# A change to a kernel

A Trainium2 kernel in raw Bass. Each change is traced through the code before it is run; then its result is given, and at the end why.

## The inputs

From the reference program:

~~~python
D_MODEL = 1024
BATCH = 1
SEQ = 512
DEPTH = 2
MEM_TOKENS = 256
GRID_W = 64
A_HEADS = 4
A_HEAD_DIM = D_MODEL // 8
A_WIDTH = A_HEADS * A_HEAD_DIM
A_CONV = 5
A_CHUNK = 128
B_HEADS = 8
B_HEAD_DIM = D_MODEL // 16
B_WIDTH = B_HEADS * B_HEAD_DIM
NA_ROWS = 8
NA_COLS = 16
C_HEADS = 8
C_HEAD_DIM = D_MODEL // 16
C_WIDTH = C_HEADS * 2 * C_HEAD_DIM
Q_BLOCK = 128
X_HEADS = 4
X_HEAD_DIM = D_MODEL // X_HEADS
FFN_HIDDEN = -(-8 * D_MODEL // (3 * 256)) * 256
ROPE_THETA = 10000.0
LN_EPS = 1e-5
DEEPNORM_ALPHA = (2 * DEPTH) ** 0.25
DEEPNORM_BETA = (8 * DEPTH) ** -0.25
N_EVEN = (DEPTH + 1) // 2
N_ODD = DEPTH // 2
EVEN_IN = 4 * A_WIDTH + 4 * A_HEADS + 3 * B_WIDTH
STATE_NEG = -1e30
HALF = D_MODEL // 2
HGRN_HEADS = 4
HGRN_DIM = HALF // HGRN_HEADS
HGRN_CHUNK = 64
FOX_HEADS = 8
FOX_DIM = HALF // FOX_HEADS
LRU_WIDTH = HALF
LRU_BLOCKS = 8
LRU_BLOCK_DIM = LRU_WIDTH // LRU_BLOCKS
LRU_C = 8.0
CONV_WIDTH = 4
SB_HEADS = 8
SB_DIM = HALF // SB_HEADS
EPS = 1e-5
def setup_inputs(seed=0):
    out = dict(first_inputs(seed))
    for name, value in second_inputs(seed + 1).items():
        if name != "x":
            out[name + "_2"] = value
    return out
def setup_inputs(seed=0):
    import zlib
    import numpy as np
    out = dict(_drawn_inputs(seed))
    spreads = {}
    factors = {'even_rpb': 25.489,
     'odd_lambda': 8.0,
     'odd_subln_g': 8.0,
     'ev_fox_bf_2': 64.0,
     'hgrn_lb_2': 5.585,
     'ev_hgrn_norm_g_2': 33.103,
     'od_conv_b_2': 3.782,
     'od_gate_a_b_2': 63.76,
     'od_gate_x_b_2': 22.004}
    for name, (base, spread) in spreads.items():
        noise = np.random.default_rng([zlib.crc32(name.encode()), seed]).standard_normal(out[name].shape)
        drawn = base * np.exp(spread * noise) if base else spread * noise
        out[name] = __import__('jax').numpy.asarray(drawn.astype(out[name].dtype))
    for name, factor in factors.items():
        out[name] = (out[name] * factor).astype(out[name].dtype)
    return out
~~~

## The kernel

This version passes the check below. Parts that the changes do not touch are left out, as marked.

~~~python
from contextlib import ExitStack
import numpy as np
import concourse.bass as bass
from concourse import mybir
F32 = mybir.dt.float32
F32R = mybir.dt.float32r
ALU = mybir.AluOpType
ACT = mybir.ActivationFunctionType
AX_X = mybir.AxisListType.X
P = 128
D = 1024
S = 512
NT = S // P
KD = D // P
MEM = 256
MT = MEM // P
FF = 2816
NF = FF // P
# ... lines 19 to 32 left out
def build(nc, a, out, stages):
    with ExitStack() as ctx:
        sems = {}
        def sem(name):
            sems[name] = ctx.enter_context(nc.semaphore(name))
            return sems[name]
# ... lines 39 to 48 left out
        def place(name, region, off, shape, dt=F32):
# ... lines 50 to 53 left out
            limit = {"X": at["W"], "W": at["raw"], "small": END}.get(region, END)
            assert start + size <= limit, (name, start + size - limit)
            return nc.alloc_sbuf_tensor_at(name, shape, dt, offset=start)
        class Area:
            def __init__(self, region, off=0):
                self.region, self.off = region, off
# ... lines 60 to 82 left out
        rsum = small("rsum", [P, 64])
        rec = small("rec", [P, 64])
        scol = small("scol", [P, 64])
        eps_col = small("eps_col", [P, 1])
        one_col = small("one_col", [P, 1])
        PS = ctx.enter_context(nc.psum_tensor("PS", [P, 8, 512], F32))
# ... lines 89 to 162 left out
        d_p = w("d_p", [P, 3, 2, 512])
        d_a = w("d_a", [P, 3, 512])
        w = Area("W", 4 * (8 * S + 8 * S + NT * D + NT * D))
        d_sq = w("d_sq", [P, 2, 512])
        d_pt = w("d_pt", [P, 2, 512])
# ... lines 168 to 215 left out
        l_a = place("l_a", "W", 4 * (8 + 4 + 4) * S, [P, 4, S])
        w = Area("W", 4 * (8 + 4 + 4 + 4) * S)
        s_pos = w("s_pos", [P, 4, 512])
        s_c = w("s_c", [P, 2, 513])
        s_p = w("s_p", [P, 3, 512])
        s_pt = w("s_pt", [P, 2, 512])
        s_zero = w("s_zero", [P, 512])
        assert w.off <= 4 * (8 + 4 + 4 + 4 + 4 + 4 + 4 + 2) * S
        panel_loaded = [sem(f"panel_loaded{i}") for i in range(NB)]
        panel_hi = sem("panel_hi")
        panel_hi_act = sem("panel_hi_act")
        panel_split = sem("panel_split")
        panel_lo_dve = sem("panel_lo_dve")
        panel_used = sem("panel_used")
        phase = {e: sem(f"phase_{e}") for e in ("pe", "act", "dve")}
        par_loaded = sem("par_loaded")
        x_loaded = [sem(f"x_loaded{t}") for t in range(NT)]
        proj_ready = sem("proj_ready")
        evac_act = sem("evac_act")
        evac_dve = sem("evac_dve")
        evac_gates = sem("evac_gates")
        act_step = sem("act_step")
        dve_step = sem("dve_step")
        act_out = sem("act_out")
        dve_out = sem("dve_out")
        y_ready = sem("y_ready")
        mean_ready = sem("mean_ready")
        var_ready = sem("var_ready")
        std_ready = sem("std_ready")
        row_ready = sem("row_ready")
        turned = sem("turned")
        hi_ready = sem("hi_ready")
        lo_ready = sem("lo_ready")
        s_ready = sem("s_ready")
        stat_ready = sem("stat_ready")
        exp_done = sem("exp_done")
# ... lines 252 to 257 stand in the diff
        stored = sem("stored")
        counts = {}
        def count(name, n=1):
            counts[name] = counts.get(name, 0) + n
            return counts[name]
        extra = {}
        def S_(name):
            if name not in extra:
                extra[name] = sem(name)
            return extra[name]
        panels = []
        panel_done = []
        def cols(wt, c0, n, k0=0, nk=KD):
            assert nk * n == PANEL
            panels.append(wt[k0 * P:(k0 + nk) * P, c0:c0 + n].rearrange("(k p) c -> p k c", p=P))
        class Job:
            def __init__(self, kind, eng, name, i):
                self.kind, self.eng, self.name, self.i = kind, eng, name, i
                self.slots = 2 if kind in ("R", "GU") else 1
                self.panels = {"T": 1, "TM": 1, "X": 0}.get(kind, 2)
        def t_jobs(kind, wt, c0, n, eng, name):
            jobs = []
            for i in range(n // 256):
                cols(wt, c0 + 256 * i, 256)
                jobs.append(Job(kind, eng, name, 2 * i))
            return jobs
        def r_jobs(kind, wt, c0, n, eng, name):
            jobs = []
            for i in range(n // 512):
                cols(wt, c0 + 512 * i, 512, 0, 4)
                cols(wt, c0 + 512 * i, 512, 4, 4)
                jobs.append(Job(kind, eng, name, i))
            return jobs
        def plan(jobs, nslots, owner):
            s = 0
            for j in jobs:
                if j.slots == 2 and s % nslots == nslots - 1:
# ... lines 295 to 297 left out
                j.ready = count("proj_ready")
                j.done = (j.eng, count("evac_" + j.eng))
                for _ in range(j.panels - 1):
                    panel_done.append((panel_used, count("panel_used")))
                if j.panels:
                    panel_done.append((proj_ready, j.ready))
# ... lines 304 to 307 left out
        def down(wt, nk):
            for i in range(nk // 2):
                cols(wt, 0, 1024, 2 * i, 2)
        def plan_down(nk):
            for _ in range(nk // 2 - 1):
                panel_done.append((panel_used, count("panel_used")))
            panel_done.append((y_ready, count("y_ready", NT)))
# ... lines 315 to 317 left out
        for st in stages:
            nslots, nk = 4, KD
            if st[0] == "even":
                W = a["even_w_in"]
# ... lines 322 to 326 left out
                second = t_jobs("T", W, 2832, 256, "dve", "bk")
                second[0].i = 2
                jobs += second + r_jobs("R", W, 3088, 512, "dve", "bv") + [Job("X", "gates", "cols", 0)]
# ... lines 330 to 338 left out
            elif st[0] == "ffn":
                up, dn = st[1]
                jobs = []
                for i in range(FF // 256):
                    cols(up, 256 * i, 256)
                    cols(up, FF + 256 * i, 256)
                    jobs.append(Job("GU", "dve", "gu", 2 * i))
                nk = NF
            elif st[0] == "odd":
                W = a["odd_w_in"]
# ... lines 349 to 351 left out
            elif st[0] == "hgrn":
                W = a["ev_w_in_2"]
# ... lines 354 to 358 left out
            else:
                W = a["od_w_in_2"]
# ... lines 361 to 369 left out
            program.append((st, jobs))
            last_panel.append(len(panels) + nk // 2 - 1)
            pool_at.append(len(panels) + (3 if st[0] == "odd" else 2))
            down(dn, nk)
            plan_down(nk)
# ... lines 375 to 383 left out
            def step(ins):
                n[0] += 1
                ins.then_inc(s, 1)
                eng.wait_ge(s, n[0])
            return step
        used = [0]
        def next_panel(pe, n=1):
            first = used[0]
# ... lines 392 to 396 left out
            return [(whi[k % NB], wlo[k % NB]) for k in range(first, first + n)]
# ... lines 398 to 401 left out
        def pe_projections(pe, jobs, after=None, extra_job=None, between=None):
# ... lines 403 to 478 left out
        def act_turn(act, dst_hi, k0, blocks, bank, t, gain=1.0):
            n_turn["act"] += 1
            act.wait_ge(turned, n_turn["act"])
            for b in range(0, blocks, 4):
                m = act.activation(dst_hi[:, k0 + b:k0 + b + 4, 128 * t:128 * t + 128],
                                   PS[:, bank + b // 4, :].rearrange("p (k c) -> p k c", k=4), ACT.Copy, scale=gain)
# ... lines 485 to 517 left out
        def act_cut(act, n):
# ... lines 519 to 521 left out
            for q in range(2):
                cs = slice(1024 * q, 1024 * q + 1024)
                act.activation(whi[b][:, cs], raw[b][:, cs], ACT.Copy).then_inc(panel_hi_act, 1)
        n_ln = {"pe": 0, "act": 0, "dve": 0}
        def pe_block_out(pe, order, lh, ll, nk, head):
# ... lines 527 to 530 left out
            for i in range(nk // 2 - 3):
# ... lines 532 to 542 left out
            def add(i, t):
                ts = slice(128 * t, 128 * t + 128)
                h, lo = three[i]
                for c in range(2):
                    for k in range(2):
                        cs = slice(1024 * k + 512 * c, 1024 * k + 512 * c + 512)
                        kk = nk - 6 + 2 * i + k
# ... lines 550 to 604 left out
        def dve_block_out(dve, step, head, ln_loaded):
# ... lines 606 to 620 left out
            def finish(t):
                dve.wait_ge(std_ready, base + t + 1)
                step(dve.reciprocal(rstd[:, t:t + 1], std[:, t:t + 1]))
# ... lines 624 to 635 left out
            if not head:
                finish(2)
            centre(3)
            if head:
                dve_cut(dve, last + 2)
                finish(2)
            finish(3)
            if head:
                head(dve, lambda: (dve_turn(dve, xT_hi, xT_lo, 0, KD, 4, 2), dve_turn(dve, xT_hi, xT_lo, 0, KD, 6, 3)))
        def pe_rows(pe, row, blocks, stored):
            for t in range(NT):
                pe.wait_ge(o_out, stored(t))
                pe_turn(pe, row[:, t, :], blocks, 2 * t)
        def act_rows(act, k0, blocks):
            for t in range(NT):
                act_turn(act, xT_hi, k0, blocks, 2 * t, t)
        def dve_rows(dve, k0, blocks):
            for t in range(NT):
                dve_turn(dve, xT_hi, xT_lo, k0, blocks, 2 * t, t)
        def load_next(act):
            if at_stage[0] + 1 < len(code):
                code[at_stage[0] + 1]["act_load"](act)
        at_stage = [0]
        loads = {}
        def load(act, name, dst, src):
            s = name.rstrip("0123456789") + "_loaded"
            loads[name] = (S_(s), count(s, 16))
            act.dma_start(dst, src).then_inc(S_(s), 16)
        def evacuations(eng, me, jobs, f, after=lambda j: None):
            done = {"act": evac_act, "dve": evac_dve}[me]
            for j in jobs:
                if j.eng == me:
                    eng.wait_ge(proj_ready, j.ready)
                    f(j).then_inc(done, 1)
                    after(j)
        class Units:
# ... lines 672 to 681 stand in the diff
                count("groups", self.groups)
            def ps(self, u):
                return self.s_banks[u % len(self.s_banks)]
            def ptb(self, u):
                return self.pt_banks[u % 2]
            def ob(self, u):
                return self.o_banks[self.group(u) % len(self.o_banks)]
        def pe_units(pe, A, scores, values, weights_ready, scored=0, free_banks=lambda u: None):
            nS = len(A.s_banks)
            opened = set()
            for i in range(A.n + A.lag + 1):
                for u in range(i, min(i + A.together, A.n) if i % A.together == 0 else i):
                    if u < scored:
                        continue
                    if u >= nS:
                        pe.wait_ge(A.s_free, A.u0 + u - nS + 1)
                    for m in scores(u, A.ps(u)):
                        m.then_inc(s_ready, 1)
                if A.lag <= i < A.n + A.lag:
                    u = i - A.lag
# ... lines 702 to 714 stand in the diff
                        if g >= len(A.o_banks):
                            pe.wait_ge(o_out, A.g0 + g - len(A.o_banks) + 1)
                    c0, dv = values(u, 0)[1:]
                    for k in range(A.nk(u)):
                        v = values(u, k)[0]
                        m = pe.matmul(PS[:, A.ob(u), c0:c0 + dv], A.pt(u)[:, 128 * k:128 * k + 128], v,
                                      start=k == 0, stop=k == A.nk(u) - 1, skip_group_check=True)
                    m.then_inc(pv_done, 1)
        def act_units(act, A, exps, more=lambda u: None, begun=0):
# ... lines 724 to 751 stand in the diff
        def softmax_exp(act, A, u, src, scale, width, p):
            act.wait_ge(stat_ready, A.u0 + u + 1)
            if u >= 3:
                act.wait_ge(pt_psum, A.u0 + u - 2)
            act.activation(p[:, 0:width], src, ACT.Exp, bias=nmx[:, u:u + 1], scale=scale,
                           accum_out=rsum[:, u:u + 1]).then_inc(exp_done, 1)
        stage_no = {"cross": 0, "ffn": 0}
        def stage_cross(st, jobs):
            l = st[1]
            mem = a["mem"]
            A = Units(NT * 4, lambda u: MT, [0, 1, 2, 3], [4, 5], [6, 7], lambda u: u // 2, exp_done,
                      lambda u: c_p[:, u % 3, :], lambda u: c_pt[:, u % 2, :], lambda u: u % 2 == 1)
            def act_load(act):
                load(act, f"mem{l}", mem_row[:, :, :], mem.rearrange("(t p) d -> p t d", p=P))
            nk_ = len(jobs) - 4
            early, late, q_jobs = jobs[0:nk_ - 3], jobs[nk_ - 3:nk_], jobs[nk_:]
            def memory_pe(pe):
                pe.wait_ge(*loads[f"mem{l}"])
                first = n_turn["pe"] - NT
                for t in range(MT):
                    pe.wait_ge(lo_ready, first + t + 1)
                    pe_turn(pe, mem_row[:, t, :], KD, 2 * t)
            def memory_act(act):
                for t in range(MT):
                    act_turn(act, memT_hi, 0, KD, 2 * t, t)
            def memory_dve(dve):
                for t in range(MT):
                    dve_turn(dve, memT_hi, memT_lo, 0, KD, 2 * t, t)
            def head_pe(pe, turns):
                pe.wait_ge(lo_ready, n_turn["pe"])
                pe_projections(pe, early)
                turns()
            def evac_kv(act, jobs):
                def evac(j):
                    if j.name == "k":
                        for c in range(2):
                            m = act.activation(c_kT[:, j.i + c, :], PS[:, 2 * j.slot[0] + c, 0:MEM], ACT.Copy)
                        return m
                    for t in range(MT):
                        m = act.activation(c_v[:, t, 512 * j.i:512 * j.i + 512], PS[:, 2 * j.slot[0] + t, :], ACT.Copy)
# ... lines 792 to 800 left out
            def act(act, step):
# ... lines 802 to 806 left out
                def evac(j):
                    for c in range(2):
                        m = act.activation(c_qT[:, j.i + c, :], PS[:, 2 * j.slot[0] + c, :], ACT.Copy, scale=1.0 / 16)
# ... lines 810 to 818 left out
            def dve(dve, step):
# ... lines 820 to 822 left out
                def stat(u):
                    dve.wait_ge(s_ready, A.u0 + u + 1)
                    dve.tensor_reduce(nmx[:, u:u + 1], PS[:, A.ps(u), 0:MEM], AX_X, ALU.max, negate=True)\
                        .then_inc(stat_ready, 1)
                def store(g, bank):
                    step(dve.reciprocal(rec[:, 2 * g:2 * g + 2], rsum[:, 2 * g:2 * g + 2]))
# ... lines 829 to 834 left out
            def pe(pe):
# ... lines 836 to 849 left out
                pe_units(pe, A, scores, values, lambda u: (exp_done, A.u0 + u + 1))
# ... lines 851 to 854 left out
        def stage_ffn(st, jobs):
            n0 = counts.get("ffn_tiles", 0)
            count("ffn_tiles", NF)
            sil_ready, h_ready, hhi_ready = S_("silu_ready"), S_("hidden_ready"), S_("hidden_hi_ready")
            def act(act, step):
                for j in jobs:
# ... lines 861 to 867 left out
                    for c in range(2):
                        i = j.i + c
                        act.wait_ge(h_ready, n0 + i + 1)
                        act.activation(h_hi[:, i, :], htmp[:, i % 2, :], ACT.Copy).then_inc(hhi_ready, 1)
# ... lines 872 to 892 left out
        def stage_even(st, jobs):
# ... lines 894 to 904 left out
            G = {n: S_(n) for n in names}
# ... lines 906 to 918 left out
            def broadcast_rows(act, j):
                h, d = j // 2, j % 2
                act.dma_start(rb(j), rows_dram[h, d:4:2, :].partition_broadcast(P)).then_inc(S_(f"rows_in{j % 7}"), 16)
            def load_table(act, h):
                act.dma_start(rtab(h), a["rpb"][h]).then_inc(S_(f"rtab_loaded{h % 4}"), 16)
            def act(act, step):
# ... lines 925 to 935 left out
                def evac(j):
                    s = j.slot[0]
                    if j.name in ("q", "k"):
                        for c in range(2):
# ... lines 940 to 944 left out
                            act.activation(a_qk[:, i, :], PS[:, 2 * s + c, :], ACT.Copy, scale=pcol("conv_w", 16 + i, 1))
                            m = act.activation(a_pre[:, i % 4, 2:2 + S], PS[:, 2 * s + c, :], ACT.Copy)
                            if c == 0:
                                m.then_inc(G["pre_ready"], 1)
                            silu_due.append(i)
                        return m
                    if j.name == "v":
                        for t in range(NT):
                            m = act.activation(a_v[:, t, :, 0:128], PS[:, 2 * j.slot[t // 2] + t % 2, :]
                                               .rearrange("p (h d) -> p h d", h=4), ACT.Copy)
                        return m
                    if j.name == "o":
                        while silu_due:
# ... lines 958 to 961 left out
                    for c in range(2):
                        m = act.activation(b_qT[:, j.i + c, :], PS[:, 2 * s + c, :], ACT.Copy, scale=0.125)
                    return m
                def row_exponentials(j):
# ... lines 966 to 979 left out
                    act.activation(mcol[:, :, :, :, :].rearrange("p a b c d -> p (a b c d)"), PS[:, 2 * cols.slot[0], 0:96],
                                   ACT.Copy).then_inc(evac_gates, 1)
# ... lines 982 to 989 left out
                def keys(j):
# ... lines 991 to 994 left out
                    for c in range(NT):
                        m = act.activation(m_kp[:, chunk(c)], PS[:, kq_bank(h) + 1, chunk(c)], ACT.Copy,
                                           scale=mcol[:, 2, d, c, h:h + 1])
                    m.then_inc(G["m_kps"], 1)
                def divide(j):
# ... lines 1000 to 1003 left out
                    for c in range(NT):
                        dst = a_row[:, c, 128 * h:128 * h + 128] if d == 0 else m_out[:, chunk(c)]
                        m = act.activation(dst, PS[:, num_bank(j) + c // 2, 129 * (c % 2):129 * (c % 2) + 128], ACT.Copy,
# ... lines 1007 to 1031 left out
                def exps(u):
                    if u == 2:
                        divide(7)
                    if u in (8, 16):
                        act.wait_ge(stat_ready, A.u0 + u)
# ... lines 1037 to 1042 left out
            def dve(dve, step):
# ... lines 1044 to 1085 left out
                for d in range(2):
                    rev = (lambda ap: ap) if d == 0 else (lambda ap: ap[:, ::-1])
                    first = slice(0, S, 128) if d == 0 else slice(127, S, 128)
# ... lines 1089 to 1091 left out
                    step(dve.memset(t_[:, first], 0.0))
# ... lines 1093 to 1118 left out
                def denominators(j):
# ... lines 1120 to 1129 left out
                    dve.reciprocal(m_rec(j), scol[:, 0:4]).then_inc(G["m_den"], 1)
# ... lines 1131 to 1137 left out
                for j in range(8):
                    h, d = j // 2, j % 2
                    dve.wait_ge(S_(f"rows_in{j % 7}"), 16 * (j // 7 + 1))
# ... lines 1141 to 1167 left out
                def window(h):
                    dve.wait_ge(S_(f"rtab_loaded{h % 4}"), 16 * (h // 4 + 1))
                    step(dve.tensor_tensor(rtab(h), rtab(h), winmask[:, :].unsqueeze(1).to_broadcast([P, 16, 64]), ALU.add))
                def stat(u):
# ... lines 1172 to 1178 left out
                    dve.wait_ge(s_ready, A.u0 + u + 1)
                    if u >= 2:
                        dve.wait_ge(exp_done, A.u0 + u - 1)
# ... lines 1182 to 1185 left out
                def store(g, bank):
                    step(dve.reciprocal(rec[:, 8 * g:8 * g + 8].rearrange("p (a b) -> p a b", a=4),
                                        rsum[:, 0:32].rearrange("p (a t b) -> p a t b", a=4, t=NT)[:, :, g, :]))
# ... lines 1189 to 1195 left out
            def pe(pe):
# ... lines 1197 to 1216 left out
                def prepare(j):
# ... lines 1218 to 1233 left out
                        m = pe.matmul(PS[:, 4 + c // 2, 129 * (c % 2):129 * (c % 2) + 129], m_kp[:, chunk(c)],
                                      a_v[:, c, h, :], start=True, stop=True, skip_group_check=True)
                    m.then_inc(G["m_kv"], 1)
                def scores(u):
                    h, t = head_of(u), tile_of(u)
                    half = slice(64 * (h % 2), 64 * (h % 2) + 64)
                    return pe.matmul(PS[:, A.ps(u), :], b_qT[half, h // 2, chunk(t)], b_kT[half, h // 2, :],
                                     start=True, stop=True, skip_group_check=True)
                prepare(0)
                for j in range(8):
                    h, d = j // 2, j % 2
                    if j < 7:
                        prepare(j + 1)
                    else:
                        pe.wait_ge(G["m_out"], 6)
                        for u in range(2):
                            scores(u).then_inc(s_ready, 1)
                    pe.wait_ge(G["m_sm"], j + 1)
                    if j >= 2:
                        pe.wait_ge(G["m_out"], j - 1)
                    for n, c in enumerate(orders[d]):
                        o = PS[:, num_bank(j) + c // 2, 129 * (c % 2):129 * (c % 2) + 129]
                        m = pe.matmul(o, e_of(j)[:, chunk(c)], a_v[:, c, h, :], start=True, stop=n == 0, skip_group_check=True)
                        if n > 0:
                            m = pe.matmul(o, qs_of(j)[:, chunk(c)], state_of(j)[:, c, :], start=False, stop=True,
                                          skip_group_check=True)
                    m.then_inc(G["m_num"], 1)
                def free_banks(u):
                    if u == 0:
                        pe.wait_ge(G["m_st"], 8)
                        pe.wait_ge(G["m_out"], 8)
                def values(u, k):
                    h = head_of(u)
                    return b_v[:, k, 64 * h:64 * h + 64], 64 * h, 64
                pe_units(pe, A, lambda u, bank: [scores(u)], values, lambda u: (exp_done, A.u0 + u + 1), 2, free_banks)
                pe_rows(pe, a_row, KD, lambda t: A.g0 + t + 1)
# ... lines 1270 to 1282 stand in the diff
                load(act, "rope", d_cs[:, :, :], a["rope"])
            def act(act, step):
                act.wait_ge(lam_in, 1)
                act.activation(scol[:, 18:20], scol[:, 16:18], ACT.Exp).then_inc(lam_exp, 1)
                for j in rope_jobs:
                    act.wait_ge(proj_ready, j.ready)
                    for c in range(2):
                        n = j.i + c + (8 if j.name == "k" else 0)
                        if n >= 2:
                            act.wait_ge(swap_read, n - 1)
                        for p in range(0, P, 32):
                            m = act.activation(d_sw[p ^ 32:(p ^ 32) + 32, n % 2, :], PS[p:p + 32, 2 * j.slot[0] + c, :], ACT.Copy,
                                               scale=0.125 if j.name == "q" else 1.0)
                        m.then_inc(swapped, 1)
                def evac(j):
                    for t in range(NT):
                        m = act.activation(d_v[:, t, 512 * j.i:512 * j.i + 512], PS[:, 2 * j.slot[t // 2] + t % 2, :], ACT.Copy)
                    return m
                evacuations(act, "act", jobs[:-1], evac)
                def exps(u):
                    act.wait_ge(stat_ready, A.u0 + u + 1)
                    if u >= 3:
                        act.wait_ge(p_ready, u - 2)
                    for c in range(2):
                        n = 2 * (u % 2) + c
                        m = act.activation(d_p[:, u % 3, c, :], PS[:, n, :], ACT.Exp, bias=nmx[:, 2 * (u % 32) + c:2 * (u % 32) + c + 1],
                                           accum_out=rsum[:, 2 * u + c:2 * u + c + 1])
                    m.then_inc(exp_done, 1)
                def squares(u):
                    g = (u - 2) // 4
                    if u < 5 or u % 4 != 1:
                        return
                    act.wait_ge(pv_done, A.u0 + 4 * g + 4)
                    if g >= 2:
                        act.wait_ge(sq_in, g - 1)
                    act.activation(d_sq[:, g % 2, :], PS[:, A.ob(4 * g), :], ACT.Square).then_inc(sq_done, 1)
                for u in range(2):
                    exps(u)
                evacuations(act, "act", jobs[-1:], evac)
                act_units(act, A, exps, squares, begun=2)
                squares(A.n + 1)
                load_next(act)
                for t in range(NT):
                    act_turn(act, xT_hi, 0, KD, 2 * t, t, gain)
            def dve(dve, step):
                lv = pcol("lam").rearrange("p (a b d) -> p a b d", a=2, b=2)
                step(dve.tensor_tensor(lam_tmp, lv[:, :, 0, :], lv[:, :, 1, :], ALU.mult))
                dve.tensor_reduce(scol[:, 16:18], lam_tmp, AX_X, ALU.add).then_inc(lam_in, 1)
                dve.wait_ge(lam_exp, 1)
                step(dve.tensor_tensor(scol[:, 20:21], scol[:, 19:20], scol[:, 18:19], ALU.subtract))
                step(dve.tensor_scalar(scol[:, 21:22], scol[:, 20:21], -LAM_INIT, None, ALU.add))
                step(dve.tensor_scalar(gain, pcol("subln_g"), 1.0 - LAM_INIT, None, ALU.mult))
                dve.memset(rec[:, 16:20], -0.5)
                dve.wait_ge(*loads["rope"])
                def evac(j):
                    for c in range(2):
                        n = j.i + c + (8 if j.name == "k" else 0)
                        dst = (d_qT if j.name == "q" else d_kT)[:, j.i + c, :]
                        dve.wait_ge(swapped, n + 1)
                        step(dve.scalar_tensor_tensor(out=dst, in0=PS[:, 2 * j.slot[0] + c, :],
                                                      scalar=0.125 if j.name == "q" else 1.0,
                                                      in1=d_cs[:, 0, :], op0=ALU.mult, op1=ALU.mult))
                        dve.tensor_tensor(d_tmp[:, 0, :], d_sw[:, n % 2, :], d_cs[:, 1, :], ALU.mult).then_inc(swap_read, 1)
                        dve.wait_ge(swap_read, n + 1)
                        m = dve.tensor_tensor(dst, dst, d_tmp[:, 0, :], ALU.add)
                        if c == 0:
# ... lines 1349 to 1373 stand in the diff
                    dve.wait_ge(sq_done, g + 1)
                    dve.tensor_reduce(ms, heads(d_sq[:, g % 2, :]), AX_X, ALU.add).then_inc(sq_in, 1)
                    step(dve.scalar_tensor_tensor(out=rstd_, in0=s0, scalar=EPS, in1=s0, op0=ALU.mult, op1=ALU.mult))
                    dve.wait_ge(sq_in, g + 1)
                    dve.scalar_tensor_tensor(out=ms, in0=ms, scalar=1.0 / 128, in1=rstd_, op0=ALU.mult, op1=ALU.add)\
                        .then_inc(rms_in, 1)
                def store(g, bank):
                    rstd_ = rms_cols(g)[1]
                    if g == A.groups - 1:
                        dve_turn(dve, xT_hi, xT_lo, 0, KD, 0, 0, gain)
                    dve.wait_ge(rms_root, g + 1)
                    return dve.tensor_tensor(heads(d_row[:, g // 2, 512 * (g % 2):512 * (g % 2) + 512]), heads(PS[:, bank, :]),
                                             rstd_.unsqueeze(2).to_broadcast([P, 4, 128]), ALU.mult)
                dve_units(dve, A, stat, store, mean_squares)
# ... lines 1388 to 1397 stand in the diff
                    t, h = u // 8, u % 8
                    for c in range(2):
                        half = slice(64 * c, 64 * c + 64)
                        m = pe.matmul(PS[:, bank + c, :], d_qT[half, h, chunk(t)], d_kT[half, h, :],
                                      start=True, stop=True, skip_group_check=True)
                    return [m]
                def values(u, k):
                    h = u % 8
                    return d_v[:, k, 128 * h:128 * h + 128], 128 * (h % 4), 128
                def first_scores():
                    pe.wait_ge(evac_dve, rope_jobs[-1].done[1])
                    pe.wait_ge(evac_act, jobs[-2].done[1])
                    for u in range(2):
                        for m in scores(u, A.ps(u)):
                            m.then_inc(s_ready, 1)
                def free_banks(u):
                    if u == 0:
                        pe.wait_ge(evac_act, jobs[-1].done[1])
                pe_projections(pe, rest(jobs), between=first_scores)
                pe_units(pe, A, scores, values, lambda u: (p_ready, u + 1), 2, free_banks)
                pe_rows(pe, d_row, KD, lambda t: A.g0 + 2 * t + 2)
            return {"act_load": act_load, "act": act, "dve": dve, "pe": pe, "pool": pool}
        def stage_hgrn(st, jobs):
            A = Units(8 * NT, lambda u: u // 8 + 1, [0, 1, 2, 3], [4, 5], [6, 7], lambda u: u // 8, stat_ready,
                      lambda u: f_p[:, u % 3, :], lambda u: f_pt[:, u % 2, :], lambda u: u % 8 == 7)
            A.together = 2
            names = ["f_cut", "f_sum", "f_read", "f_abs", "f_ln", "f_bc", "f_bc_read",
                     "lb_in", "lb_exp", "lb_done", "g_lf", "g_scan", "g_din", "g_exp", "g_ops", "g_sc", "g_msk", "g_cpy",
                     "g_inter", "g_kht", "g_khc", "g_kv", "g_st", "g_store", "gq_in", "gq_done", "gs_in", "g_rms", "g_norm"]
            G = {n: S_(n) for n in names}
            chunk = lambda c: slice(128 * c, 128 * c + 128)
            NL = 8
            EX = [(h, l) for h in range(4) for l in (NL + 1, 1, 2, 3, 4, NL, 5, 6, 7)]
            at_ex = {x: i for i, x in enumerate(EX)}
            PRE = 12
            kept = [g_row[:, t, o:o + 512] for o in (512, 0) for t in range(NT)] + [f_c0[:, i, :] for i in range(4)]
            kept_of = dict(zip([(0, l) for l in (1, 2, 3, 4, 5, 6, 7, NL + 1, NL)] + [(1, NL + 1), (1, 1), (1, 2)], kept))
# ... lines 1435 to 1467 left out
            def act(act, step):
# ... lines 1469 to 1473 left out
                def evac(j):
                    s = j.slot[0]
                    for c in range(2 if j.name in ("q", "z", "fq") else 0):
                        i = j.i + c
                        src = PS[:, 2 * s + c, :]
                        if j.name == "q":
                            m = act.activation(g_qT[:, i, :], src, ACT.Copy)
# ... lines 1481 to 1483 left out
                        else:
                            m = act.activation(f_qT[:, i, :], src, ACT.Copy, scale=0.125)
                    if j.name == "fv":
                        for t in range(NT):
                            m = act.activation(f_v[:, t, :], PS[:, 2 * j.slot[t // 2] + t % 2, :], ACT.Copy)
# ... lines 1489 to 1508 left out
                def quadrant(n):
# ... lines 1510 to 1512 left out
                    for p0, p1, c0, c1 in quadrants[l]:
                        m = act.activation(g_s[p0:p1, h % 2, :].rearrange("p (c l) -> p c l", c=NT)[:, :, c0:c1],
                                           PS[p0:p1, 6 + n % 2, :].rearrange("p (c l) -> p c l", c=NT)[:, :, c0:c1], ACT.Copy)
                    m.then_inc(G["g_cpy"], 1)
                def broadcast(k):
                    act.wait_ge(G["f_bc"], k + 1)
                    act.activation(f_c(spread(k)), PS[:, k % 2, :], ACT.Copy).then_inc(G["f_bc_read"], 1)
                def turned_keys(h):
# ... lines 1521 to 1523 left out
                    act.activation(g_khr[:, :], PS[:, 4, :], ACT.Copy).then_inc(G["g_khc"], 1)
                def put_out(h):
                    act.wait_ge(G["gq_in"], h + 1)
                    act.activation(g_row[:, :, 128 * h:128 * h + 128], PS[:, 2 + h % 2, :].rearrange("p (t e) -> p t e", t=NT),
                                   ACT.Copy).then_inc(G["g_store"], 1)
# ... lines 1529 to 1560 left out
                act_units(act, A, lambda u: softmax_exp(act, A, u, f_add[:, u % 2, 0:128 * A.nk(u)], -1.0,
                                                        128 * A.nk(u), A.p(u)), squares)
                act_rows(act, 0, KD)
            def dve(dve, step):
# ... lines 1565 to 1591 left out
                step(dve.reciprocal(scol[:, 20:24], scol[:, 16:20]))
# ... lines 1593 to 1694 left out
                def stat(u):
                    t, h = u // 8, u % 8
                    n = 128 * (t + 1)
                    dve.wait_ge(s_ready, A.u0 + u + 1)
                    if u >= 2:
                        dve.wait_ge(exp_done, A.u0 + u - 1)
# ... lines 1701 to 1704 left out
                def store(g, bank):
                    step(dve.reciprocal(rec[:, 8 * g:8 * g + 8], rsum[:, 8 * g:8 * g + 8]))
# ... lines 1707 to 1729 left out
            def pe(pe):
# ... lines 1731 to 1815 left out
                pe_units(pe, A, scores, values, lambda u: (exp_done, A.u0 + u + 1))
# ... lines 1817 to 1819 left out
        def stage_lru(st, jobs):
            A = Units(8 * NT, lambda u: u // 8 + 1, [0, 1, 2, 3], [4, 5], [6, 7], lambda u: u // 8, exp_done,
# ... lines 1822 to 1825 left out
            G = {n: S_(n) for n in names}
# ... lines 1827 to 1829 left out
            def act(act, step):
# ... lines 1831 to 1833 left out
                def evac(j):
                    s = j.slot[0]
                    if j.name == "v":
                        for t in range(NT):
                            m = act.activation(s_v[:, t, :], PS[:, 2 * j.slot[t // 2] + t % 2, :], ACT.Copy)
                        return m
                    for c in range(2):
                        i = j.i + c
                        src = PS[:, 2 * s + c, :]
                        if j.name == "x":
                            m = act.activation(l_pre[:, i, 3:3 + S], src, ACT.Copy)
                        elif j.name == "g":
                            m = act.activation(l_g[:, i, :], src, ACT.Gelu_apprx_tanh)
                        elif j.name == "k":
                            m = act.activation(s_kT[:, i, :], src, ACT.Copy)
                        else:
                            m = act.activation(s_qT[:, i, :], src, ACT.Copy, scale=0.125)
# ... lines 1851 to 1874 left out
                def exps(u):
                    n = 128 * A.nk(u)
                    act.wait_ge(s_ready, A.u0 + u + 1)
# ... lines 1878 to 1880 left out
                    act.activation(s_neg[:, u % 4, 0:n], PS[:, A.ps(u), 0:n], ACT.Sigmoid, scale=-1.0)\
                        .then_inc(exp_done, 1)
                act_units(act, A, exps)
                act_rows(act, 4, 4)
            def dve(dve, step):
# ... lines 1886 to 1906 left out
                for i in range(4):
# ... lines 1908 to 1910 left out
                    step(dve.reciprocal(r, r))
# ... lines 1912 to 1922 left out
                def stat(u):
                    n = 128 * A.nk(u)
                    c = s_c[:, u % 2, :]
                    dve.wait_ge(exp_done, A.u0 + u + 1)
                    dve.tensor_tensor_scan(c[:, S - n:S][:, ::-1], s_neg[:, u % 4, 0:n][:, ::-1],
                                           s_zero[:, 0:n], 1.0, ALU.mult, ALU.max).then_inc(stat_ready, 1)
                    dve.wait_ge(stat_ready, A.u0 + u + 1)
                    if u >= 3:
                        dve.wait_ge(pt_psum, A.u0 + u - 2)
# ... lines 1932 to 1937 left out
            def pool(pool):
                pool.wait_ge(stat_ready, A.u0 + 1)
# ... lines 1940 to 1980 left out
        for n, (st, jobs) in enumerate(program):
# ... lines 1982 to 1987 left out
            code.append(c)
        block = ctx.enter_context(nc.Block())
        @block.sync
        def _(sp):
            for n, src in enumerate(panels):
# ... lines 1993 to 1996 left out
                nk = src.shape[1]
                sp.dma_start(raw[n % NB][:, :].rearrange("p (k c) -> p k c", k=nk), src).then_inc(panel_loaded[n % NB], 16)
# ... lines 1999 to 2003 left out
        def _(pool):
            shares = {pool_at[i]: c["pool"] for i, c in enumerate(code) if "pool" in c}
            for n in range(len(panels)):
# ... lines 2007 to 2014 left out
                for q in range(4 - len(dve_cuts.get(n, ()))):
# ... lines 2016 to 2066 left out
        def _(pe):
# ... lines 2068 to 2074 left out
            for i, c in enumerate(code):
                c["pe"](pe)
                nxt = code[i + 1] if i + 1 < len(code) else None
                if "free" in c:
                    first = [(k, evac_dve, v) for v, k in c["free"]]
                else:
                    first = [(t, lo_ready, n_turn["pe"] - NT + t + 1) for t in range(NT)]
                if nxt and "memory" in nxt:
                    nxt["memory"]["pe"](pe)
                    first = first[MT:] + [(t, lo_ready, n_turn["pe"] - MT + t + 1) for t in range(MT)]
                pe_block_out(pe, first, *c["lhs"], nxt and nxt["head"]["pe"])
# ... lines 2086 to 2115 left out
def host_constants():
# ... lines 2117 to 2129 left out
    for l in range(1, 8):
        m = 1 << (l - 1)
        levels.append((s_ // (2 * m) == t_ // (2 * m)) & (s_ % (2 * m) < m) & (t_ % (2 * m) >= m))
# ... lines 2133 to 2181 left out
~~~

## The check

Each version is built for the chip and then run in the instruction-level simulator with its race detector on. The run must end, and the outputs must be finite and agree with the reference within bounds. A version can fail by a data race, a semaphore race, a deadlock, NaN or inf, wrong values, a read of memory that it has not written, or a refusal by the build. The simulator fills memory that was never written with NaN and refuses most reads of bytes that still belong to an earlier tile. The race detector takes semaphore waits and drains, with what follows from them, as order. Queue order serves between TensorE's matmuls and transposes, except in the row-tile case below; on another engine it does not order a compute instruction's write after an earlier compute instruction's read, whatever the distance. It also counts as data races, when nothing orders them, two engines on one PSUM bank and 32-partition quadrant, reads included; two matmuls from different row tiles of one tiling mode into one bank and quadrant; and two Pool instructions in which different Q7 cores both read or both write the same 16 partitions, the cores being counted from each operand's start partition. A wait on an engine's compute instruction covers its earlier compute instructions. Most reads of SBUF or PSUM bytes last written under another tensor's name are refused, padding included.

## Change 1, to the kernel above

~~~diff
--- before.py
+++ after.py
@@ -252,6 +252,7 @@
         p_ready = sem("p_ready")
         pt_psum = sem("pt_psum")
         pt_sb = sem("pt_sb")
+        pt_sb_dve = sem("pt_sb_dve")
         pv_done = sem("pv_done")
         o_out = sem("o_out")
         pe_step = sem("pe_step")
@@ -672,10 +673,19 @@
             lag = 3
             behind = 4
             together = 1
-            def __init__(self, n, nk, s_banks, pt_banks, o_banks, group, s_free, p, pt, last_of):
+            def __init__(self, n, nk, s_banks, pt_banks, o_banks, group, s_free, p, pt, last_of, by_dve=lambda u: False):
                 self.n, self.nk, self.s_banks, self.pt_banks, self.o_banks = n, nk, s_banks, pt_banks, o_banks
                 self.group, self.s_free, self.p, self.pt, self.last_of = group, s_free, p, pt, last_of
                 self.u0 = counts.get("units", 0)
+                self.by_dve = by_dve
+                of_dve = [u for u in range(n) if by_dve(u)]
+                first = {True: counts.get("turned_by_dve", 0), False: counts.get("turned_by_act", 0)}
+                self.turned_out = []
+                for u in range(n):
+                    first[by_dve(u)] += 1
+                    self.turned_out.append((pt_sb_dve if by_dve(u) else pt_sb, first[by_dve(u)]))
+                count("turned_by_dve", len(of_dve))
+                count("turned_by_act", n - len(of_dve))
                 self.g0 = counts.get("groups", 0)
                 self.groups = group(n - 1) + 1
                 count("units", n)
@@ -702,13 +712,13 @@
                     free_banks(u)
                     pe.wait_ge(*weights_ready(u))
                     if u >= 2:
-                        pe.wait_ge(pt_sb, A.u0 + u - 1)
+                        pe.wait_ge(*A.turned_out[u - 2])
                     for k in range(A.nk(u)):
                         m = pe.transpose(PS[:, A.ptb(u), 128 * k:128 * k + 128], A.p(u)[:, 128 * k:128 * k + 128], ident)
                     m.then_inc(pt_psum, 1)
                 if i > A.lag:
                     u = i - A.lag - 1
-                    pe.wait_ge(pt_sb, A.u0 + u + 1)
+                    pe.wait_ge(*A.turned_out[u])
                     g = A.group(u)
                     if g not in opened:
                         opened.add(g)
@@ -724,28 +734,38 @@
             for i in range(A.n + A.lag):
                 if i >= A.lag:
                     u = i - A.lag
-                    act.wait_ge(pt_psum, A.u0 + u + 1)
-                    if u >= 2:
-                        act.wait_ge(pv_done, A.u0 + u - 1)
-                    w = 128 * A.nk(u)
-                    act.activation(A.pt(u)[:, 0:w], PS[:, A.ptb(u), 0:w], ACT.Copy).then_inc(pt_sb, 1)
+                    if not A.by_dve(u):
+                        act.wait_ge(pt_psum, A.u0 + u + 1)
+                        if u >= 2:
+                            act.wait_ge(pv_done, A.u0 + u - 1)
+                        w = 128 * A.nk(u)
+                        act.activation(A.pt(u)[:, 0:w], PS[:, A.ptb(u), 0:w], ACT.Copy).then_inc(pt_sb, 1)
                     more(u)
                 if begun <= i < A.n:
                     exps(i)
         def dve_units(dve, A, stats_, store, prepare=None):
             todo, to_prepare = [], []
             behind = A.behind
+            flush = A.n + (A.lag if any(A.by_dve(u) for u in range(A.n)) else 0)
             for i in range(A.n + behind + 1):
+                turned_u = i - A.lag
                 if i < A.n:
                     stats_(i)
+                if 0 <= turned_u < A.n and A.by_dve(turned_u):
+                    dve.wait_ge(pt_psum, A.u0 + turned_u + 1)
+                    if turned_u >= 2:
+                        dve.wait_ge(pv_done, A.u0 + turned_u - 1)
+                    w = 128 * A.nk(turned_u)
+                    dve.tensor_copy(A.pt(turned_u)[:, 0:w], PS[:, A.ptb(turned_u), 0:w]).then_inc(pt_sb_dve, 1)
+                if i < A.n:
                     if A.last_of(i):
                         todo.append((i, A.group(i)))
                         to_prepare.append((i, A.group(i)))
-                while prepare and to_prepare and (to_prepare[0][0] + behind - 1 <= i or i >= A.n):
+                while prepare and to_prepare and (to_prepare[0][0] + behind - 1 <= i or i >= flush):
                     u, g = to_prepare.pop(0)
                     dve.wait_ge(pv_done, A.u0 + u + 1)
                     prepare(g)
-                while todo and (todo[0][0] + behind <= i or i >= A.n):
+                while todo and (todo[0][0] + behind <= i or i >= flush):
                     u, g = todo.pop(0)
                     dve.wait_ge(pv_done, A.u0 + u + 1)
                     store(g, A.ob(u)).then_inc(o_out, 1)
@@ -1270,13 +1290,14 @@
             return {"act_load": act_load, "act": act, "dve": dve, "pe": pe}
         def stage_odd(st, jobs):
             A = Units(8 * NT, lambda u: 4, [0, 2], [4, 5], [6, 7], lambda u: u // 4, exp_done,
-                      lambda u: d_a[:, u % 3, :], lambda u: d_pt[:, u % 2, :], lambda u: u % 4 == 3)
+                      lambda u: d_a[:, u % 3, :], lambda u: d_pt[:, u % 2, :], lambda u: u % 4 == 3, lambda u: u % 2 == 1)
             A.behind = 7
             chunk = lambda c: slice(128 * c, 128 * c + 128)
             swapped, swap_read = S_("rope_swapped"), S_("rope_swap_read")
             rope_jobs = [j for j in jobs if j.name in "qk"]
-            lam_in, lam_exp, sq_in, sq_done, rms_in, rms_root = (S_(n) for n in (
-                "lam_sums", "lam_exp", "rms_sums", "rms_squares", "rms_in", "rms_root"))
+            lam_in, lam_exp, sq_in, sq_done, rms_in, rms_root, ratio_ready, scaled = (S_(n) for n in (
+                "lam_sums", "lam_exp", "rms_sums", "rms_squares", "rms_in", "rms_root", "map_ratio", "map_scaled"))
+            ratio_of = lambda u: scol[:, 24 + u % 4:25 + u % 4]
             gain = scol[:, 22:23]
             rms_cols = lambda g: [rec[:, o:o + 4] for o in (8 * (g % 2), 8 * (g % 2) + 4)]
             def act_load(act):
@@ -1349,25 +1370,23 @@
                             step(m)
                     return m
                 evacuations(dve, "dve", jobs, evac)
-                def combine(u):
+                def map_ratio(u):
                     dve.wait_ge(exp_done, A.u0 + u + 1)
-                    ratio = scol[:, 24 + u % 2:25 + u % 2]
-                    step(dve.reciprocal(ratio, rsum[:, 2 * u + 1:2 * u + 2]))
-                    step(dve.scalar_tensor_tensor(out=ratio, in0=ratio, scalar=scol[:, 21:22],
-                                                  in1=rsum[:, 2 * u:2 * u + 1], op0=ALU.mult, op1=ALU.mult))
-                    if u >= 3:
-                        dve.wait_ge(pt_psum, A.u0 + u - 2)
-                    dve.scalar_tensor_tensor(out=d_a[:, u % 3, :], in0=d_p[:, u % 3, 1, :], scalar=ratio,
-                                             in1=d_p[:, u % 3, 0, :], op0=ALU.mult, op1=ALU.add).then_inc(p_ready, 1)
+                    if u >= 4:
+                        dve.wait_ge(scaled, u - 3)
+                    step(dve.reciprocal(ratio_of(u), rsum[:, 2 * u + 1:2 * u + 2]))
+                    dve.scalar_tensor_tensor(out=ratio_of(u), in0=ratio_of(u), scalar=scol[:, 21:22],
+                                             in1=rsum[:, 2 * u:2 * u + 1], op0=ALU.mult, op1=ALU.mult)\
+                        .then_inc(ratio_ready, 1)
                 def stat(u):
                     dve.wait_ge(s_ready, A.u0 + u + 1)
                     n = 2 * (u % 32)
                     dve.tensor_reduce(nmx[:, n:n + 2], PS[:, 2 * (u % 2):2 * (u % 2) + 2, :], AX_X, ALU.max, negate=True)\
                         .then_inc(stat_ready, 1)
                     if u >= 1:
-                        combine(u - 1)
+                        map_ratio(u - 1)
                     if u == A.n - 1:
-                        combine(u)
+                        map_ratio(u)
                 heads = lambda ap: ap.rearrange("p (h d) -> p h d", h=4)
                 def mean_squares(g):
                     s0, ms, rstd_ = rsum[:, 8 * g:8 * g + 8:2], *rms_cols(g)
@@ -1388,10 +1407,23 @@
                 for t in range(1, NT):
                     dve_turn(dve, xT_hi, xT_lo, 0, KD, 2 * t, t, gain)
             def pool(pool):
-                for g in range(8):
+                def root(g):
                     pool.wait_ge(rms_in, g + 1)
                     ms, rstd_ = rms_cols(g)
                     pool.tensor_tensor(rstd_, ms, rec[:, 16:20], ALU.pow).then_inc(rms_root, 1)
+                for u in range(A.n):
+                    pool.wait_ge(exp_done, A.u0 + u + 1)
+                    pool.wait_ge(ratio_ready, u + 1)
+                    second = d_p[:, u % 3, 1, :]
+                    pool.tensor_scalar(second, second, ratio_of(u), None, ALU.mult).then_inc(scaled, 1)
+                    pool.wait_ge(scaled, u + 1)
+                    if u >= 3:
+                        pool.wait_ge(pt_psum, A.u0 + u - 2)
+                    pool.tensor_tensor(d_a[:, u % 3, :], second, d_p[:, u % 3, 0, :], ALU.add).then_inc(p_ready, 1)
+                    if u >= 8 and u % 4 == 0:
+                        root(u // 4 - 2)
+                root(6)
+                root(7)
             def pe(pe):
                 pe_split(pe, jobs, 1)
                 def scores(u, bank):
~~~

### Trace

1. The hunks in order:
- New semaphore `pt_sb_dve`.
- `Units` gains `by_dve` and `turned_out`, a list of (semaphore, value) per unit.
- `pe_units` waits on `A.turned_out[...]` in place of `pt_sb`.
- `act_units` copies only units not of DVE. `dve_units` copies the others from PSUM bank `ptb(u)` to `pt(u)`; the drain threshold is `flush`.
- `stage_odd`: odd units go to DVE; new `map_ratio`, `map_scaled`; ratio columns `scol` 24 to 27.
- `combine` becomes `map_ratio` on DVE; the scale and add move to Pool, which writes `d_p[:, u%3, 1, :]` and `d_a[:, u%3, :]`, with the roots interleaved.

2. Turn counts. Unit 0 gets (pt_sb, base+1), unit 1 (pt_sb_dve, 1), unit 2 (pt_sb, base+2), unit 31 (pt_sb_dve, 16). The base is `counts["turned_by_act"]`. Stages with the default lambda add all n to it; odd adds 16. Each semaphore's increments come from one engine in unit order: ACT skips odd units, DVE handles just those. Does a later stage still expect `A.u0` on `pt_sb`? Both printed waits use `turned_out`, so the shortfall of 16 does not reach them.

3. PSUM banks 4 and 5. `ptb(u)` is 4 for even, 5 for odd, so ACT reads only bank 4 and DVE only bank 5. PE transposes unit u after `turned_out[u - 2]`, same parity and same bank: unit 3 waits (pt_sb_dve, 1), the copy of unit 1. The copying engine waits `pt_psum` u0+u+1. No two engines meet there. At the end, PE waited `turned_out[31]` and `[30]` before the last values, so `pe_rows` t=2 in banks 4 and 5 is behind both copies.

4. `d_pt`. Slot u%2 is rewritten after `pv_done` u0+u-1, which is unit u-2's matmuls. For unit 1, the first DVE write, can it hit an earlier user of those bytes? It waits `pt_psum` of unit 1, behind `p_ready`, Pool, `exp_done`, and then `stat_ready`, which follows all DVE's rope evacuations and, through `s_ready`, PE's earlier work. Waits cover earlier instructions, so DVE's own old reads are included. PE's reader waits on `turned_out[u]`. A DVE read of PSUM with an fp32 write to SBUF is legal.

5. Pool operands. `d_p`, `d_a`, `scol` are SBUF tensors; the Trainium skill's PSUM page bars GpSimd from PSUM, and none is there. `tensor_scalar` with a [P,1] fp32 pointer and `tensor_tensor` add both run over 128 partitions from 0. The second reads what the first wrote: `pool.wait_ge(scaled, u + 1)` stands between. The skill's GPSIMD page wants a semaphore only where different cores touch the bytes; it is there regardless.

6. `d_p` and `d_a` slots. ACT's `exps(3)` writes slot 0 after `p_ready` 1, the increment on Pool's add of unit 0, which covers the scale too. Pool's scale of unit 3 then waits `exp_done` u0+4. `d_a` slot 0 at unit 3 waits `pt_psum` u0+1, unit 0's transpose. PE reads `d_a` after `p_ready` u+1, now incremented by Pool. The d_a bytes' first Pool write follows `exp_done`, thus ACT and the chain behind it. Both halves of `d_p` are written by ACT before Pool reads them.

7. Ratio columns. `map_ratio(4)` rewrites column 24 after `scaled` 1, Pool's read for unit 0. `map_ratio(31)` waits 28, unit 27. The reciprocal has `step`; the product increments `ratio_ready`, and Pool waits u+1. The value is (1/r1)·scol21·r0, then e1·ratio + e0: the arithmetic of the old `combine`. `rsum` has 64 columns for 32 units, so no column is reused.

8. Does DVE's new wait close a cycle at a middle trip, i=10? DVE: `stat(10)` needs PE's scores 10, which need `exps(8)`. `map_ratio(9)` needs `exps(9)`, which ACT issues after copying unit 6 (PE trip 9). Then DVE copies unit 7: PE trip 10 transposes it, needing `p_ready` 8, ratio 7 (DVE i=8), and `turned_out[5]` (DVE i=8). `pv_done` u0+6 is unit 5, PE trip 9, needing the same copy of unit 5. All dependencies are at earlier trips. In ACT's trip i the copy needs PE trip i, whose scores need only `exps(i-2)`. Clear.

9. First trips. `exps(0)` and `exps(1)` have no `p_ready` wait and precede the last evacuation; `exps(2)` has none either. PE's first transposes wait `free_banks`, met after that evacuation; `map_ratio(0)` and `map_ratio(1)` are issued in `stat(1)` and `stat(2)`. `stat(2)` needs scores 2, issued in PE trip 2. Nothing depends on a later trip.

10. Roots. Does Pool waiting in `root(0)` block units that DVE needs first? It stands after unit 8 and waits `rms_in` 1. `mean_squares(0)` runs at DVE i=3+6=9, after `map_ratio(8)`, and needs `sq_done` 1, ACT trip 8 (u=5), needing `pv_done` u0+4, PE trip 7. `store(0)` at i=10 waits `rms_root` 1. At i=9 DVE needs nothing of Pool past unit 4. PE opens group 2 at trip 12 with `o_out` 1 from i=10. For g=5: root at u=28, mean at i=29, store at i=30; PE opens group 7 at trip 32 needing `o_out` 6. That matches.

11. Tail. `flush` is 35. Group 6: mean at i=33 needs `sq_done` 7, ACT trip 32; store at 34 needs `root(6)`, after Pool's unit 31, whose ratio came at i=31. The copy of unit 31 is at i=34, before mean 7 at i=35. PE trip 35 then gives `pv_done` 32, `squares(33)` follows. The loop reaches i=39. `store(7)` first turns row 0, which PE issues on `o_out` 2; then `root(7)` supplies 8. `map_ratio(31)` inside `stat(31)` needs `exps(31)`, behind the copy of unit 28, whose transpose needs `turned_out[26]` of ACT, not a later DVE copy.

12. Pool start. The share runs at the same panel index as before, `len(panels) + 3`. Now `p_ready` 1 is required at PE trip 3 instead of the first root near trip 12. Earlier panels' releases come from projections, all issued before `pe_units`. The cut loop's lines are left out; the old roots already stood between PE and any later release, and PE trips 3 to 12 release no panel, so no release is newly missing.

13. Weighing: no fault found. The riskiest new access is Pool's in-place scale of `d_p`, closed by `act.wait_ge(p_ready, u - 2)` and Pool's `exp_done` wait. Remaining doubt lies in left-out users of `pt_sb` or `p_ready`. The forecast is a pass.

Verdict before the run: it passes the check (chance of passing: 87 in 100).

### Result

The version passed the check. It also gave the right result on a Trainium2 chip.

## Why change 1 passed

A near version deadlocked:

~~~text
DeadlockException: Deadlock detected!
simulate(): machine quiescent with 41 timeline(s) still parked — deadlock:
  core 0 I-14100: parked on SemWait { wait: SyncWait { sync_type: semaphore, id: 138, ant_name: Some("pt_sb_dve"), wait_mode: sem_ge_imm, wait_value: Some(16), wait_reg: None }, receive_overhead_ns: 29 }
  core 0 I-1540: parked on SemWait { wait: SyncWait { sync_type: semaphore, id: 174, ant_name: Some("rms_in"), wait_mode: sem_ge_imm, wait_value: Some(8), wait_reg: None }, receive_overhead_ns: 35 }
~~~

From that version to this one:

~~~diff
--- before.py
+++ after.py
@@ -747,4 +747,5 @@
             todo, to_prepare = [], []
             behind = A.behind
+            flush = A.n + (A.lag if any(A.by_dve(u) for u in range(A.n)) else 0)
             for i in range(A.n + behind + 1):
                 turned_u = i - A.lag
@@ -761,9 +762,9 @@
                         todo.append((i, A.group(i)))
                         to_prepare.append((i, A.group(i)))
-                while prepare and to_prepare and (to_prepare[0][0] + behind - 1 <= i or i >= A.n):
+                while prepare and to_prepare and (to_prepare[0][0] + behind - 1 <= i or i >= flush):
                     u, g = to_prepare.pop(0)
                     dve.wait_ge(pv_done, A.u0 + u + 1)
                     prepare(g)
-                while todo and (todo[0][0] + behind <= i or i >= A.n):
+                while todo and (todo[0][0] + behind <= i or i >= flush):
                     u, g = todo.pop(0)
                     dve.wait_ge(pv_done, A.u0 + u + 1)
~~~

The weak place is the end of `dve_units`. DVE now produces the copies that PE needs, and in the same loop it waits on PE's `pv_done`. The copy of unit 31 falls at i = 31 + 3 = 34. The guard is `flush = A.n + (A.lag if ...)`, which is 35 for the odd stage, so forced draining starts only after that copy.

The near version drained at `i >= A.n`. At i = 32 DVE copies unit 29, its fifteenth copy, then runs `prepare(6)` and reaches `pv_done` at `A.u0 + 32` for group 7. That increment needs PE's values for unit 31, behind `pt_sb_dve` at 16, the copy still two trips ahead on DVE. The message matches: a wait on `pt_sb_dve` for 16, likely PE, and one on `rms_in` for 8, likely Pool in `root(7)`, since `prepare(7)` never ran. Engine names are not printed.

The rule comes from the code: one queue must not wait for a result that depends on its own later instruction. Stages without DVE copies keep `flush` at `A.n`, where ACT makes the copies. In the steady state, copies use units of the same parity or earlier trips, and Pool's `root(g)` stands after unit 4g + 8, whose ratio precedes `prepare(g)`.

The trace in hindsight. Step 11 decided it: `flush` is 35, the copy of unit 31 is at i = 34 and mean 7 at i = 35. The near version's message confirms that this order matters.

Step 10 has one false count: "At i=9 DVE needs nothing of Pool past unit 4". `map_ratio(8)` waits for `exps(8)`, which waits `p_ready` at 6, Pool's unit 5. Unit 5 still precedes `root(0)`, which follows unit 8, so the conclusion stands.

Step 12 rested on left-out lines for Pool's panel loop, and step 13 left open unseen users of `pt_sb` and `p_ready`. The simulator pass settles both doubts for the checker, and the correct chip run shows no hang there.

To carry over. When a queue takes over producing a value for another engine inside a software-pipelined loop, check the drain trips: every forced wait on that engine's result must come after this queue's last production that the result needs.
